# A change to a kernel

A Trainium2 kernel in raw Bass. Each change is traced through the code before it is run; then its result is given, and at the end why.

## The inputs

From the reference program:

~~~python
D_MODEL = 1024
BATCH = 1
SEQ = 256
DEPTH = 2
HEAD_DIM = 64
N_MIXERS = 2
DSW_GROUPS = ((128, 1), (512, 4), (2048, 16))
DSW_N_GROUPS = len(DSW_GROUPS)
DSW_HEADS_PER_GROUP = D_MODEL // (2 * HEAD_DIM)
DSW_HEADS = DSW_N_GROUPS * DSW_HEADS_PER_GROUP
DSW_OUT_WIDTH = DSW_HEADS_PER_GROUP * HEAD_DIM
MOBA_HEADS = D_MODEL // HEAD_DIM
MOBA_BLOCK = 256
MOBA_TOPK = 3
MOBA_Q_CHUNK = 32
D_FF = 4 * D_MODEL
REL_BUCKETS = 32
REL_MAX_DISTANCE = 2048
BIAS_HEADS = max(DSW_HEADS, MOBA_HEADS)
N_A_LAYERS = (DEPTH + 1) // 2
N_B_LAYERS = DEPTH // 2
EPS = 1e-6
NEG = -1e30
SCALE = HEAD_DIM ** -0.5
CTX_LEN = 256
GRID_W = 64
ROPE_THETA = 10000.0
QBLK = 128
A_HEADS = (D_MODEL // 2) // HEAD_DIM
A_KV_HEADS = A_HEADS // 4
A_WIDTH = A_HEADS * HEAD_DIM
B_WIDTH = D_MODEL - A_WIDTH
CONV_WIDTH = 31
AB_IN = A_WIDTH + 2 * A_KV_HEADS * HEAD_DIM + 2 * B_WIDTH
C_HEADS = (D_MODEL // 2) // HEAD_DIM
C_KV_HEADS = C_HEADS // 4
C_WIDTH = C_HEADS * HEAD_DIM
WINDOW = 128
def setup_inputs(seed=0):
    out = dict(first_inputs(seed))
    for name, value in second_inputs(seed + 1).items():
        if name != "x":
            out[name + "_2"] = value
    return out
def setup_inputs(seed=0):
    import zlib
    import numpy as np
    out = dict(_drawn_inputs(seed))
    spreads = {}
    factors = {'norm_mix': 4.647,
     'norm_ffn': 3.232,
     'a_q_gain': 8.0,
     'a_k_gain': 8.0,
     'b_q_gain': 8.0,
     'b_k_gain': 8.0,
     'ctx_2': 3.723,
     'mod_b_2': 2.802,
     'ln1_g_2': 8.0,
     'ln2_g_2': 5.759,
     'q_norm_a_2': 8.0,
     'k_norm_a_2': 8.0,
     'conv_b_2': 8.0,
     'conv_ln_g_2': 8.0,
     'conv_ln_b_2': 8.0,
     'q_norm_c_2': 8.0,
     'k_norm_c_2': 22.826,
     'sink_c_2': 8.0,
     'pool_scale_2': 8.0,
     'rt_grp_b_2': 8.0,
     'rt_exp_b_2': 8.0}
    for name, (base, spread) in spreads.items():
        noise = np.random.default_rng([zlib.crc32(name.encode()), seed]).standard_normal(out[name].shape)
        drawn = base * np.exp(spread * noise) if base else spread * noise
        out[name] = jnp.asarray(drawn.astype(out[name].dtype))
    for name, factor in factors.items():
        out[name] = (out[name] * factor).astype(out[name].dtype)
    return out
~~~

## The kernel

This version passes the check below. Parts that the changes do not touch are left out, as marked.

~~~python
from contextlib import ExitStack
import numpy as np
import concourse.bass as bass
from concourse import mybir
def Record(**fields):
    return type("Record", (), fields)
F32, I32, U32 = mybir.dt.float32, mybir.dt.int32, mybir.dt.uint32
ALU, ACT, AX = mybir.AluOpType, mybir.ActivationFunctionType, mybir.AxisListType.X
P = 128
D = 1024
KD = D // P
SEQ = CTX = 256
HD = 64
SCALE = HD ** -0.5
EPS = 1e-6
NEG = -1e30
BANK = 512
# ... lines 18 to 29 left out
EG, EPG = 4, 8
# ... lines 31 to 122 left out
    def tiles(self, n, trips=1):
# ... lines 124 to 133 left out
class Count:
    def __init__(self, eng, sem, start=0):
        self.eng, self.sem, self.n = eng, sem, start
# ... lines 137 to 139 left out
    def wait(self):
        self.eng.wait_ge(self.sem, self.n)
def build(nc, ins, out):
    ctx = ExitStack()
    with ctx:
# ... lines 145 to 163 left out
        hx = sb("hx", [P, 2, D])
        xn = sb("xn", [P, 2, D])
# ... lines 166 to 178 left out
        PS = ctx.enter_context(nc.psum_tensor("PS", [P, 8, BANK], F32))
# ... lines 180 to 182 left out
        ident = C("ident")
        def area(off, *shape):
            n = int(np.prod(shape))
            assert off + n <= ARENA, (off, n)
            a = arena[:, off:off + n]
            if len(shape) == 2:
                return a.rearrange("p (a b) -> p a b", a=shape[0])
            if len(shape) == 3:
                return a.rearrange("p (a b c) -> p a b c", a=shape[0], b=shape[1])
            return a
        XT = area(0, KD, SEQ + CTX)
# ... lines 194 to 202 left out
        tokens_d = dram("tokens_d", (SEQ + CTX, D))
        rows_d = dram("rows_d", (SEQ + CTX, 4, D))
        mod_d = dram("mod_d", (2, 2, 6 * D))
        R = Ring()
# ... lines 207 to 230 left out
        T_cd, T_cdo = R.tiles(3), R.tiles(2)
# ... lines 232 to 234 left out
        def use(tile, i=0):
            return i * tile.per + tile.first
        def tile_full(eng, tile, i=0):
            eng.wait_ge(full[tile.slot], (use(tile, i) + 1) * 16)
        def tile_used(eng, tile, i=0):
# ... lines 240 to 245 left out
        def norm_stage(src, dst, gain, shift, ready, bank=0, col=0, spare=None):
            s, b = shared("norm", squares=2, root=2, norm=2, turned=4, out_act=4, out_dve=4)
            return Record(src=src, dst=dst, gain=gain, shift=shift, ready=ready, s=s, b=b, bank=bank,
                           squares=[xn[:, t] if spare is None else spare for t in range(2)],
                           total=small[:, col:col + 2], root=small[:, col + 4:col + 6],
                           inverse=small[:, col + 6:col + 8],
                           turned=(s.turned, b.turned + 4),
                           done=[(s.out_act, b.out_act + 4), (s.out_dve, b.out_dve + 4)],
                           read=[(s.norm, b.norm + 2), (s.squares, b.squares + 2)])
        def raw_norm_stage(src, gain, added, order, banks, col, inverse_col):
            rooted = int(order is BY_TOKENS)
            s, b = shared("norm", squares=2, root=rooted, norm=rooted, turned=4, out_act=2, out_dve=2)
            return Record(src=src, gain=gain, added=added, order=order, banks=banks, s=s, b=b,
                          total=small[:, col:col + 2], eps2=small[:, col + 2:col + 4], root=small[:, col + 4:col + 6],
                          inverse=small[:, inverse_col:inverse_col + 2],
# ... lines 261 to 263 left out
        def own_steps(dve):
            return counts.setdefault("own", Count(dve, s_own))
        def at(eng, *events):
            for s, v in events:
                eng.wait_ge(s, v)
        def pe_norm(pe, n):
            for t in range(2):
                pe.wait_ge(n.s.norm, n.b.norm + t + 1)
                for k in range(KD):
                    col = (k % 2) * SEQ + t * P
                    mm = pe.transpose(PS[:, n.bank + k // 2, col:col + P], xn[:, t, k * P:(k + 1) * P], ident)
                    if t == 1 and k % 2:
                        mm.then_inc(n.s.turned, 1)
        def pe_raw_turn(pe, n, i):
# ... lines 278 to 282 left out
            mm.then_inc(n.s.turned, 1)
        def act_raw_out(act, n, i):
            t, h = n.order[i]
            act.wait_ge(n.s.turned, n.b.turned + i + 1)
# ... lines 287 to 289 left out
            out.then_inc(n.s.out_act, 1)
        def dve_raw_out(dve, n, i):
            t, h = n.order[i]
            dve.wait_ge(n.s.turned, n.b.turned + i + 1)
            dve.tensor_tensor(XL[:, 4 * h:4 * h + 4, t * P:(t + 1) * P],
                              PS[:, n.banks[i], :].rearrange("p (k t) -> p k t", k=4),
                              n.gain[:, 4 * h:4 * h + 4].unsqueeze(2).to_broadcast([P, 4, P]), ALU.mult)\
               .then_inc(n.s.out_dve, 1)
        def act_raw_square(act, n, t):
            for h in range(2):
                at(act, *n.added(t, h))
            act.activation(xn[:, t], n.src[:, t], ACT.Square, accum_out=n.total[:, t:t + 1]).then_inc(n.s.squares, 1)
        def act_raw_root(act, n):
            act.wait_ge(n.s.squares, n.b.squares + 2)
            root(act, n.root, n.total, D).then_inc(n.s.root, 1)
        def dve_raw_scales(dve, n):
            dve.wait_ge(n.s.root, n.b.root + 1)
            own = own_steps(dve)
            own(dve.tensor_scalar(n.eps2, n.total, EPS / D, EPS * EPS, ALU.mult, ALU.add))
            dve.reciprocal(n.inverse, n.root).then_inc(n.s.norm, 1)
            own.wait()
        def dve_raw_square_inverse(dve, n):
            dve.wait_ge(n.s.squares, n.b.squares + 2)
            own = own_steps(dve)
            own(dve.tensor_scalar(n.eps2, n.total, 1.0 / D, EPS, ALU.mult, ALU.add))
            own.wait()
            own(dve.reciprocal(n.inverse, n.eps2))
            own.wait()
        def pe_awake(pe, bank, n):
            for _ in range(n):
                pe.matmul(PS[:, bank, :], ones, const[:, 0:BANK], start=True, stop=True)
        def root(act, dst, total, n, eps=None):
# ... lines 322 to 324 left out
        def act_norm_sums(act, n, tiles=(0, 1)):
# ... lines 326 to 329 left out
        def act_norm_sum(act, n, t):
            act.activation(n.squares[t], n.src[:, t], ACT.Square, accum_out=n.total[:, t:t + 1])\
               .then_inc(n.s.squares, 1)
            act.wait_ge(n.s.squares, n.b.squares + t + 1)
            root(act, n.root[:, t:t + 1], n.total[:, t:t + 1], D).then_inc(n.s.root, 1)
        def act_norm(act, n, table_ready=()):
            act_norm_sums(act, n)
            at(act, *table_ready)
            norm_out(act, n, 0)
        def dve_norm_rows(dve, n):
            own = own_steps(dve)
            at(dve, *n.ready)
            for t in range(2):
                dve.wait_ge(n.s.root, n.b.root + t + 1)
                own(dve.reciprocal(n.inverse[:, t:t + 1], n.root[:, t:t + 1]))
                own.wait()
                dve.tensor_scalar(xn[:, t], n.src[:, t], n.inverse[:, t:t + 1], None, ALU.mult)\
                   .then_inc(n.s.norm, 1)
        def dve_norm(dve, n, between=None):
            dve_norm_rows(dve, n)
# ... lines 350 to 355 stand in the diff
                    eng.wait_ge(n.s.turned, n.b.turned + k // 2 + 1)
                src, dst = PS[:, n.bank + k // 2, (k % 2) * SEQ:(k % 2 + 1) * SEQ], n.dst[:, k, :]
                g, b = n.gain[:, k:k + 1], None if n.shift is None else n.shift[:, k:k + 1]
                if half == 0:
                    if b is None:
                        eng.activation(dst, src, ACT.Copy, scale=g).then_inc(n.s.out_act, 1)
                    else:
                        eng.activation(dst, src, ACT.Identity, scale=g, bias=b).then_inc(n.s.out_act, 1)
                elif b is None:
                    eng.tensor_scalar(dst, src, g, None, ALU.mult).then_inc(n.s.out_dve, 1)
                else:
                    eng.tensor_scalar(dst, src, g, b, ALU.mult, ALU.add).then_inc(n.s.out_dve, 1)
        def qkv_stage(src, units, normed, squares, rotated=None, hold=False, raw=None, halves=None):
            n = sum(bool(w.qk) for w in units)
            released = 0 if hold else len({id(w.tile) for w in units})
            s, b = shared("heads", product=len(units) - released, square=n, sum=n,
                          root=n, norm=n, turned=n, out=n, value=sum(w.v is not None for w in units))
# ... lines 373 to 395 left out
        def heads(n, dst, gain=None, rope=None, dup=1):
# ... lines 397 to 427 left out
        def quad_stage(raw, single, quads, dst_of, normed, squares, buffers, sums, mixed, t1, t2, halves=None):
# ... lines 429 to 440 left out
            s, b0 = shared("heads", product=first + 5 * n_q, square=n_qk, sum=n_qk, root=n_qk, norm=n_qk,
                           turned=n_qk, out=n_qk, value=n_v)
# ... lines 443 to 626 left out
        def dve_head_norm(dve, q, w, own, between=None):
# ... lines 628 to 715 left out
        def dve_qkv(dve, q, between=None):
            own = own_steps(dve)
            for u, w in enumerate(q.units):
# ... lines 719 to 733 left out
                dst = q.normed[:, w.n % 3, 0:h * w.qk.dup * HD].rearrange("p (h c d) -> p h c d", c=w.qk.dup, d=HD)
# ... lines 735 to 757 left out
        def paired_attention(steps, ready, probs, turned, turned_bank, score_bank, score_bufs, out_bank, biased=True,
                             sinks=None):
# ... lines 760 to 823 left out
        def act_pairs(act, a, between=None):
            s, b0, n = a.s, a.b, len(a.steps)
            for i in range(n + 1):
                if i < n:
                    for u in range(2):
# ... lines 829 to 832 left out
                        else:
# ... lines 834 to 836 left out
                            src, scale = pair_scores(a, i, u), SCALE
# ... lines 838 to 853 left out
        def dve_pairs(dve, a, between=None):
            s, b0, n, own = a.s, a.b, len(a.steps), own_steps(dve)
# ... lines 856 to 871 left out
            def plain_tops(i):
                bank = a.score_bank(i, 0)
# ... lines 874 to 897 left out
        def proj_stage(src, units, ready, temp=None, bank=lambda u: u % 8):
            n = len(units)
            s, b = shared("project", product=n - len({id(w.tile) for w in units}),
                          gated=n * (units[0].gate is not None), added=n)
            products = 0
            for u, w in enumerate(units):
                if all(later.tile is not w.tile for later in units[u + 1:]):
                    w.done = (used[w.tile.slot], w.tile.first + 1)
                else:
                    products += 1
                    w.done = (s.product, b.product + products)
            return Record(src=src, units=units, s=s, b=b, ready=ready, done=[(s.added, b.added + n)], bank=bank,
                           temp=temp if temp is not None else xn[:, :, 0:BANK])
        def pe_proj(pe, x, first=0):
            at(pe, *x.ready)
            for u, w in enumerate(x.units):
                if u < first:
                    continue
                tile_full(pe, w.tile)
                if u >= 8:
                    pe.wait_ge(x.s.added, x.b.added + u - 7)
                for i, (k, rhs) in enumerate(w.terms):
                    mm = pe.matmul(PS[:, x.bank(u), :], x.src(k)[:, w.t * P:(w.t + 1) * P], rhs,
                                   start=(i == 0), stop=(i == len(w.terms) - 1))
                mm.then_inc(w.done[0], 1)
        def pe_proj_part(pe, x, u, first, last):
            w = x.units[u]
            tile_full(pe, w.tile)
            for i in range(first, last):
                k, rhs = w.terms[i]
                mm = pe.matmul(PS[:, x.bank(u), :], x.src(k)[:, w.t * P:(w.t + 1) * P], rhs,
                               start=(i == 0), stop=(i == len(w.terms) - 1))
            if last == len(w.terms):
                mm.then_inc(w.done[0], 1)
        def dve_proj(dve, x, units=None):
            for u, w in enumerate(x.units):
                if units is not None and u not in units:
                    continue
                gated = x.temp[:, u % 2, :]
                at(dve, w.done)
                src = PS[:, x.bank(u), :]
                if w.gate is not None:
                    dve.tensor_tensor(gated, src, w.gate, ALU.mult).then_inc(x.s.gated, 1)
                    dve.wait_ge(x.s.gated, x.b.gated + u + 1)
                    src = gated
                dve.tensor_tensor(w.res, w.res, src, ALU.add).then_inc(x.s.added, 1)
# ... lines 944 to 1137 left out
        def paired_steps(pairs, groups, k_pair0, v, bias_of, ready_of, out):
            steps = []
            for p in range(pairs):
                for t in range(2):
                    scores, values, keys = [], [[], []], P * (t + 1)
                    for g in range(groups):
                        c = g * GH // 2 + p
                        for u in range(2):
                            half = slice(u * HD, (u + 1) * HD)
                            scores.append((u, g * keys, qkT[half, c, t * P:(t + 1) * P], qkT[half, k_pair0 + c, 0:keys]))
                            values[u] += [v[:, kt, (2 * c + u) * HD:(2 * c + u + 1) * HD] for kt in range(t + 1)]
                    steps.append(Record(scores=scores, values=values, width=groups * keys,
                                         bias=[bias_of(p, u)[:, :, SEQ - keys:SEQ] for u in range(2)],
# ... lines 1151 to 1196 left out
        def pe_logits(pe, m, tiles):
            pe.wait_ge(m.s.weights, m.b.weights + 64)
            for t in tiles:
                for k in range(KD):
                    mm = pe.matmul(PS[:, 4, t * (EG + NE):(t + 1) * (EG + NE)], XT[:, k, t * P:(t + 1) * P],
                                   m.rw[:, k, :], start=(k == 0), stop=(k == KD - 1))
            mm.then_inc(m.s.logits, 1)
# ... lines 1204 to 1207 left out
        def mid_ready(eng, tile):
            if tile.slot is None:
                eng.wait_ge(tile.loaded, tile.loaded_at)
            else:
                tile_full(eng, tile)
        def mid_done(tile):
            return tile.done if tile.slot is None else used[tile.slot]
        def mid_used(eng, tile):
            if tile.slot is None:
# ... lines 1217 to 1231 stand in the diff
            for t in range(T):
                mm = pe.matmul(PS[:, 5, (t + 1) * NE:(T + 1) * NE].rearrange("p (t e) -> p t e", e=NE), ones,
                               m.picked[:, t:t + 1, :].to_broadcast([P, T - t, NE]), start=False, stop=(t == T - 1))
            mm.then_inc(s.rank, 1)
            def slot_ids(marks, first, width):
                for half in range(2):
                    for n in range(2 * T):
                        mm = pe.matmul(PS[half * CAP:(half + 1) * CAP, 7, first:first + width], m.slot_hot[:, n, :],
                                       marks[:, n, :], start=(n == 0), stop=(n == 2 * T - 1))
# ... lines 1241 to 1247 stand in the diff
                                   Xg[0:CAP, u, :].rearrange("p (m k) -> p k m", k=KD)[:, k, :],
                                   ident[0:CAP, 0:CAP], start=True, stop=True, is_transpose=k > 0)
                mm.then_inc(done, 1)
# ... lines 1251 to 1259 left out
            def turn_h(done):
                for k in range(4):
                    mm = pe.matmul(PS[:, 6, k * CAP:(k + 1) * CAP],
                                   hid[CAP:P, :].rearrange("p (m k) -> p k m", k=4)[:, k, :], ident[CAP:P, CAP:P],
# ... lines 1264 to 1344 left out
                    pe.wait_ge(o.step, i * STEPS + Y_COPIED)
        def combine_order(T):
# ... lines 1347 to 1359 stand in the diff
                               accum_out=m.gsum[:, t:t + 1]).then_inc(s.group_exp, 1)
            act.wait_ge(s.expert_gap, b0.expert_gap + 1)
            act.activation(m.ratio, m.gap, ACT.Exp).then_inc(s.expert_exp, 1)
# ... lines 1363 to 1369 left out
            def x_out(u, done):
                act.copy(XgT[:, u, :], PS[:, 4 + u, :]).then_inc(done, 1)
            def swish_gate(u, done):
                act.activation(swish[CAP:P, :], PS[0:CAP, u, :], ACT.Silu).then_inc(done, 1)
            def y_out(u, done):
                act.copy(Yo[:, u, :], PS[:, 2 + u, :]).then_inc(done, 1)
# ... lines 1376 to 1427 left out
            for n, t in enumerate(combine_order(T)):
                act.wait_ge(s.fetched[n], (b0.fetched0, b0.fetched2)[n // 2] + 16)
                act.activation(fetched[:, n, 0, :], fetched[:, n, 0, :], ACT.Copy, scale=m.wts[:, 0, t:t + 1])\
                   .then_inc(s.weighted, 1)
        def dve_moe(dve, m, first=None, after=None):
            s, b0, T, n = m.s, m.b, m.tiles, 2 * m.tiles
            step = own_steps(dve)
            def do(ins):
                step(ins)
                step.wait()
# ... lines 1438 to 1440 left out
                return a.to_broadcast(shape)
            def flat(a):
# ... lines 1443 to 1449 stand in the diff
            groups, shape = m.logits[:, :, 0:EG], [P, T, EG]
            do(dve.tensor_reduce(m.gtop, groups, AX, ALU.max))
            do(dve.tensor_tensor(m.gmark, groups, over(m.gtop, shape, 2), ALU.is_equal))
# ... lines 1453 to 1456 left out
            do(dve.scalar_tensor_tensor(m.masked, m.masked, NEG, m.logits[:, :, EG:], ALU.mult, ALU.add))
# ... lines 1458 to 1465 left out
            dve.tensor_scalar(m.ngtop, m.gtop, -1.0, None, ALU.mult).then_inc(s.group_top, 1)
            dve.tensor_tensor(m.gap, m.etop[:, :, 1], m.etop[:, :, 0], ALU.subtract).then_inc(s.expert_gap, 1)
# ... lines 1468 to 1488 left out
                row_done(dve.tensor_scalar(m.row[:, first:last], PS[:, 7, first:last], -2.0, C("half"),
                                           ALU.mult, ALU.add))
# ... lines 1491 to 1525 left out
            def weights():
                dve.wait_ge(s.expert_exp, b0.expert_exp + 1)
                dve.wait_ge(s.group_exp, b0.group_exp + T)
# ... lines 1529 to 1673 left out
        def shift_of(l, j, which):
            c = l * 96 + j * 48 + 24 * which
            return modT[:, c:c + KD]
        def gain_of(l, j, which):
            c = ((l * 2 + j) * 2 + which) * KD
            return modg[:, c:c + KD]
        second = [Record(l=l) for l in range(2)]
        for L in second:
            l = L.l
            L.s, L.b = shared("layer", rope_loaded=48, rope_ready=6, gate1=16 * (2 - l), gate2=16 * (2 - l))
        s_mod = sems("mod", "rows turned copied gain")
        s_cx = sem("ctx_loaded")
        mod_ready = [(s_mod.copied, 1), (s_mod.gain, 4)]
        L = second[0]
        L.nc = norm_stage(cx, XT[:, :, SEQ:SEQ + CTX], gain_of(0, 1, 0), shift_of(0, 1, 0),
                          [(s_cx, 16)] + mod_ready)
        L.nx = norm_stage(hx, XT[:, :, 0:SEQ], gain_of(0, 0, 0), shift_of(0, 0, 0), f_b.done + mod_ready)
        Tq, Tk = T_ab[0:2]
        def attention_units(Tq, Tk, q_tiles, k_tiles, qg, kg):
            us = []
            for t in q_tiles:
                rope = (rope_tab[:, 0, 0, t * HD:(t + 1) * HD], rope_tab[:, 0, 1, t * HD:(t + 1) * HD]) if t < 2 else None
                us.append(unit(Tq, t, qk=heads(8, qT2[:, :, t * P:(t + 1) * P], rope=rope,
                                               gain=None if rope else vcol(qg))))
            for t in k_tiles:
                rope = (rope_tab[:, 1, 0, t * HD:(t + 1) * HD], rope_tab[:, 1, 1, t * HD:(t + 1) * HD]) if t < 2 else None
                us.append(unit(Tk, t, width=256, qk=heads(2, kT2[:, :, t * P:(t + 1) * P], rope=rope, dup=2,
                                                          gain=None if rope else vcol(kg)), v=v2[:, t, :], v_src=P))
            return us
        L.qc = qkv_stage(XT, attention_units(Tq, Tk, (2, 3), (2, 3), "q_norm_a_2", "k_norm_a_2"), hold=True, **rope_bufs)
        L.q = qkv_stage(XT, attention_units(Tq, Tk, (0, 1), (0, 1), "q_norm_a_2", "k_norm_a_2"), **rope_bufs)
        def grouped_steps(tiles, out, keys_of, bias_of=None):
            steps = []
            for p in range(4):
                kv = p // 2
                for t in range(tiles):
                    k0, k1 = keys_of(t)
                    halves = [slice(u * HD, (u + 1) * HD) for u in range(2)]
                    steps.append(Record(
# ... lines 1713 to 1715 left out
                        bias=[bias_of(t)] * 2 if bias_of else None, bias_ready=[]))
# ... lines 1717 to 1732 left out
        s_conv = sems("conv", "w_rows w_turned w_ready taps diagonal product evicted part pooled mean centred squared var root inverse scaled out")
        CONV_PE, CONV_POOL, CONV_DVE = 3, 2, 2
        parts = [modacc[:, 2, :], modacc[:, 3, :], modbias[:, :]]
        DIAGS = 2 * D // P
        diags = xn[:, :, :].rearrange("p a (n c) -> p (a n) c", c=P)
        glu_done = [(s_glu.out, 8)]
        conv_done = [(s_conv.taps, 2 * CONV_DVE * TAPS), (s_conv.evicted, 1), (s_conv.pooled, TAPS - 1)]
        L.at = second_attention(grouped_steps(4, ot_ab, lambda t: (0, 512) if t < 2 else (SEQ, SEQ + CTX)),
                                L.qc.done + L.q.done + glu_done, 6, biased=False)
        def out_units(T, *groups):
# ... lines 1743 to 1754 stand in the diff
                          spare=area(12544, D))
        pooled_in = area(7168, 2, BANK)
        units = attention_units(T_cd[0], T_cd[1], (0, 1), (0, 1, 2, 3), "q_norm_c_2", "k_norm_c_2")
        units += [unit(T_cd[2], t, v=pooled_in[:, t, :]) for t in range(2)]
        L.q = qkv_stage(XT, units, **rope_bufs)
# ... lines 1760 to 1762 left out
        pooled = xn[:, :, :].rearrange("p a b -> p (a b)")[:, 0:4 * SEQ].rearrange("p (a b) -> p a b", a=4)
        MT1 = area(4096, 8, SEQ)
        s_band = sems("band", "loaded table weights sinks")
        s_pool = sems("pool", "mean out")
        pool_steps, pool_base = shared("quads", mixed=1, copied=1)
        sinks = small[:, 128:144].rearrange("p (s h) -> p s h", s=2)
        s_nsinks = sem("sinks_negated")
        L.at = second_attention(
# ... lines 1771 to 1778 stand in the diff
        hid = area(4608, BANK)
        hidT = area(12288, 4, CAP)
        Yo = area(12544, 2, BANK)
        token_rows = area(6144, 2, D)
# ... lines 1783 to 1786 left out
        spare_pieces = (
            dict(gate_a=always_free,
                 down_a=[(area(0, 4, D), 0)],
                 gate_b=[(modacc[:, :, :], 0), (xn[:, :, :].rearrange("p a (b c) -> p (a b) c", c=BANK), 4)],
                 up_b=[(eighths(16576, 4), 0), (eighths(10240, 4), 4)]),
            dict(gate_a=[(eighths(8192, 4), 0), (eighths(15616, 4), 4)],
                 up_a=always_free,
                 down_a=[(area(0, 4, D), 0)],
                 gate_b=[(modacc[:, :, :], 0), (xn[:, :, :].rearrange("p a (b c) -> p (a b) c", c=BANK), 4)],
                 up_b=[(eighths(17664, 3), 0), (modbias[:, :].rearrange("p (a b) -> p a b", a=1), 3),
                       (eighths(10240, 4), 4)]))
        def moe_stage(l, tiles, T):
            m = Record(l=l, tiles=tiles, T=T, over=blocks_most(tiles * P) - NE)
# ... lines 1800 to 1812 stand in the diff
            m.spare = {}
            for n, part in enumerate([p for p in ("gate_a", "up_a", "down_a", "gate_b", "up_b") if p in spare_pieces[l]]):
# ... lines 1815 to 1822 left out
            m.s.token_stored = (m.s.token_stored0, m.s.token_stored1)
# ... lines 1824 to 1849 left out
        moes = [moe_stage(0, 4, T_moe[0]),
# ... lines 1851 to 1863 left out
        for name, row in VEC.items():
# ... lines 1865 to 1876 left out
        def vector_loads(eng, loaded, which):
            for dst, src in vector_rows[which]:
                eng.dma_start(dst, src).then_inc(loaded, 16)
        def expert(w, l, e, k):
            return w[l, bass.ds(e, 1), :, :].rearrange("a (p k) n -> p (a k) n", k=k)
        def spare_source(part):
            name, half = part.split("_")
# ... lines 1884 to 1886 left out
        def spare_load(eng, m, part, *which):
# ... lines 1888 to 1890 left out
            for n in which:
                piece, first = tile.pieces[n]
                eng.dma_start(piece, src[:, first:first + piece.shape[1], :]).then_inc(tile.loaded, 16)
# ... lines 1894 to 2002 left out
        def _(pe):
# ... lines 2004 to 2029 left out
            def turn_mod(l, bank):
                pe.wait_ge(s_mod.rows, 16 * (l + 1))
                pe.transpose(PS[:, bank, 0:96], modrows[0:96, l, :], ident[0:96, 0:96]).then_inc(s_mod.turned, 1)
# ... lines 2033 to 2101 left out
            for u in range(2):
                pe_proj_part(pe, L0.pr, u, 0, 4)
# ... lines 2104 to 2107 left out
            for u in range(2, 6):
                pe_proj_part(pe, L0.pr, u, 0, 4)
            pe.wait_ge(s_conv.out, 4)
            for u in range(6):
# ... lines 2112 to 2125 stand in the diff
            at(pe, *L1.nx.done)
            pe_qkv(pe, L1.q)
            at(pe, *L1.q.done)
            pe_pairs(pe, L1.at)
            at(pe, *L1.at.done)
            at(pe, (s_band.table, 16), (s_band.weights, 16))
# ... lines 2132 to 2136 left out
            mm.then_inc(s_pool.mean, 1)
            pe.wait_ge(pool_steps.copied, pool_base.copied + 1)
            for g in range(4):
# ... lines 2140 to 2151 stand in the diff
            vector_loads(act, s_vfirst, slice(0, 1))
            vector_loads(act, s_vrows, slice(1, N_VACT))
            act.dma_start(diag, ins["shape_diag"]).then_inc(s_diag, 16)
# ... lines 2155 to 2214 left out
            def pool_parts(first, last):
                for k in range(first, min(last, TAPS)):
                    src = glu[:, CONV_POOL, :, k:k + SEQ]
                    if k == 0:
                        act.activation(conv[:, CONV_POOL], src, ACT.Identity, bias=vcol("conv_b_2", CONV_POOL),
                                       scale=convw[:, CONV_POOL, 0:1]).then_inc(s_conv.part, 1)
# ... lines 2221 to 2223 left out
                    act.activation(parts[k % len(parts)].rearrange("p (s t) -> p s t", s=2), src, ACT.Copy,
                                   scale=convw[:, CONV_POOL, k:k + 1]).then_inc(s_conv.part, 1)
# ... lines 2226 to 2231 left out
            act.activation(conv2[:, CONV_PE, :], PS[:, 7, :], ACT.Identity, bias=vcol("conv_b_2", CONV_PE))\
# ... lines 2233 to 2237 left out
            root(act, conv_sq[:, 1, :], PS[:, 7, :], BANK).then_inc(s_conv.root, 1)
            for c in range(4):
                act.wait_ge(s_conv.scaled, c + 1)
                act.activation(MT[:, 4 + c, :], conv2[:, c, :], ACT.Silu, bias=vcol("conv_ln_b_2", c),
                               scale=vcol("conv_ln_g_2", c)).then_inc(s_conv.out, 1)
            at(act, (s_mod.turned, 2), (s_conv.pooled, TAPS - 1), *L0.at.done)
            spare_load(act, moes[0], "gate_a", 0)
            spare_load(act, moes[0], "gate_b", 0)
            spare_load(act, moes[0], "up_b", 0)
# ... lines 2247 to 2254 stand in the diff
            act_norm_sum(act, L1.nx, 0)
            norm_out(act, L1.nc, 0)
            act_norm_sums(act, L1.nx, tiles=(1,))
# ... lines 2258 to 2260 left out
            act.wait_ge(s_pool.mean, 1)
            act.copy(pooled.rearrange("p a b -> p (a b)"), PS[:, 0:2, :].rearrange("p a b -> p (a b)"))\
               .then_inc(pool_steps.copied, 1)
            act.wait_ge(pool_steps.mixed, pool_base.mixed + 1)
            for g in range(4):
                act.activation(MT1[:, 4 + g, :], PS[:, 2 + g // 2, (g % 2) * SEQ:(g % 2 + 1) * SEQ], ACT.Copy,
                               scale=vcol("pool_scale_2", g)).then_inc(s_pool.out, 1)
            at(act, *L1.at.done)
            spare_load(act, moes[1], "up_a", 0, 1)
            spare_load(act, moes[1], "gate_b", 0)
# ... lines 2271 to 2278 stand in the diff
            dve.memset(silu_c[:, :, :], 0.0).then_inc(s_set, 1)
            dve.memset(ones, 1.0).then_inc(s_set, 1)
# ... lines 2281 to 2295 left out
            own = own_steps(dve)
# ... lines 2297 to 2311 left out
            def modulation(l, bank):
                dve.wait_ge(s_mod.turned, l + 1)
                dve.tensor_copy(modT[:, l * 96:(l + 1) * 96], PS[:, bank, 0:96]).then_inc(s_mod.copied, 1)
                dve.wait_ge(s_mod.copied, l + 1)
                for j in range(2):
                    for which in range(2):
                        sc = l * 96 + j * 48 + 24 * which + 8
                        dve.scalar_tensor_tensor(gain_of(l, j, which), modT[:, sc:sc + KD], 1.0,
                                                 vcol(("ln1_g_2", "ln2_g_2")[which], l * KD, KD), ALU.add, ALU.mult)\
                           .then_inc(s_mod.gain, 1)
# ... lines 2322 to 2342 left out
            def rope_tables(L):
                dve.wait_ge(L.s.rope_loaded, L.b.rope_loaded + 48)
                for v in range(2):
                    gain = rope_gain[:, v, :]
                    tab = rope_tab[:, v, 0, :].rearrange("p (t d) -> p t d", t=2)
                    dve.tensor_tensor(tab, rope_src[:, 0, :].rearrange("p (t d) -> p t d", t=2),
                                      gain.unsqueeze(1).to_broadcast([P, 2, HD]), ALU.mult).then_inc(L.s.rope_ready, 1)
                    tab = rope_tab[:, v, 1, :].rearrange("p (t d) -> p t d", t=2)
                    src = rope_src[:, 1, :].rearrange("p (t d) -> p t d", t=2)
                    for a, b in ((0, HD // 2), (HD // 2, 0)):
                        dve.tensor_tensor(tab[:, :, a:a + HD // 2], src[:, :, a:a + HD // 2],
                                          gain[:, b:b + HD // 2].unsqueeze(1).to_broadcast([P, 2, HD // 2]),
                                          ALU.mult).then_inc(L.s.rope_ready, 1)
# ... lines 2356 to 2371 left out
            def tap(n):
                stream, k, c = 1 - n // (CONV_DVE * TAPS), n // CONV_DVE % TAPS, n % CONV_DVE
                src, dst = glu[:, c, stream, k:k + SEQ], conv[:, c, stream, :]
# ... lines 2375 to 2407 left out
            dve.wait_ge(s_conv.root, 1)
            dve.reciprocal(conv_sq[:, 2, :], conv_sq[:, 1, :]).then_inc(s_conv.inverse, 1)
            dve.wait_ge(s_conv.inverse, 1)
# ... lines 2411 to 2413 left out
            dve.wait_ge(L0.s.gate1, L0.b.gate1 + 32)
            dve_proj(dve, L0.pr, range(4))
# ... lines 2416 to 2424 stand in the diff
            dve_moe(dve, moes[0], first=lambda: rope_tables(L1), after=norms_beside)
            at(dve, L1.nc.turned)
# ... lines 2427 to 2430 left out
            at(dve, L1.nx.turned)
            dve_qkv(dve, L1.q)
            dve.wait_ge(s_band.sinks, 16)
            dve.tensor_scalar(sinks[:, 1, :], sinks[:, 0, :], -1.0, None, ALU.mult).then_inc(s_nsinks, 1)
# ... lines 2435 to 2443 stand in the diff
            vector_loads(pool, s_vrows_pool, slice(N_VACT, N_VLOADS))
            pool.wait_ge(s_bsb, 2)
            def bias_store(rows, dst):
                for first in range(0, dst.shape[0], 8):
                    src = bass.AP(tensor=rows.tensor, offset=rows.offset + first * ARENA + P - 1,
                                  ap=[[ARENA, 8], [-1, P], [1, SEQ]])
                    pool.dma_start(dst[first:first + 8], src).then_inc(s_bd, 16)
# ... lines 2451 to 2455 left out
            def bias_load_b(half):
                pool.dma_start(bias_bufs_b[half], bias_b[8 * half:8 * half + 8].rearrange("h p k -> p h k"))\
                    .then_inc(s_bias[half], 16)
# ... lines 2459 to 2481 left out
            def rope_loads(L, q_name, k_name):
                pool.dma_start(rope_src.rearrange("p a b -> p (a b)"), ins["shape_rope"]).then_inc(L.s.rope_loaded, 16)
                for v, name in enumerate((q_name, k_name)):
                    pool.dma_start(rope_gain[:, v, :], ins[name][0:1, :].to_broadcast([P, HD]))\
                        .then_inc(L.s.rope_loaded, 16)
            def gate_loads(L, which, streams, sem):
                c = slice((3 * which + 2) * D, (3 * which + 3) * D)
                for j in range(streams):
                    pool.dma_start(gates[:, j, :], mod_d[L.l, j:j + 1, c].to_broadcast([P, D])).then_inc(sem, 16)
# ... lines 2491 to 2512 left out
            pool.dma_start(pool_w, ins["pool_w_2"][0].rearrange("g c d -> c g d")).then_inc(s_band.weights, 16)
# ... lines 2514 to 2525 left out
    arrays.update(shape_table=table, shape_diag=diag, shape_rope=rope, shape_window=window, shape_pool=band)
    ins = {name: nc.dram_tensor(name, a.shape, mybir.dt.from_np(a.dtype), kind="ExternalInput").ap()
           for name, a in arrays.items()}
# ... lines 2529 to 2531 left out
~~~

## The check

Each version is built for the chip and then run in the instruction-level simulator with its race detector on. The run must end, and the outputs must be finite and agree with the reference within bounds. A version can fail by a data race, a semaphore race, a deadlock, NaN or inf, wrong values, a read of memory that it has not written, or a refusal by the build. The simulator fills memory that was never written with NaN and refuses most reads of bytes that still belong to an earlier tile.

## Change 1, to the kernel above

~~~diff
--- before.py
+++ after.py
@@ -350,6 +350,37 @@
             if between:
                 between()
             norm_out(dve, n, 1)
+        def tile_done(n, t):
+            return [(n.s.out_act, n.b.out_act + 2 * (t + 1)), (n.s.out_dve, n.b.out_dve + 2 * (t + 1))]
+        def pe_norm_tile(pe, n, t):
+            pe.wait_ge(n.s.norm, n.b.norm + t + 1)
+            if t:
+                at(pe, *tile_done(n, t - 1))
+            for k in range(KD):
+                mm = pe.transpose(PS[:, n.bank + k // 4, (k % 4) * P:(k % 4 + 1) * P], xn[:, t, k * P:(k + 1) * P], ident)
+                if k % 4 == 3:
+                    mm.then_inc(n.s.turned, 1)
+        def act_norm_tile(act, n, t):
+            at(act, *n.tile_ready[t])
+            act_norm_sum(act, n, t)
+        def dve_norm_tile(dve, n, t):
+            own = own_steps(dve)
+            dve.wait_ge(n.s.root, n.b.root + t + 1)
+            own(dve.reciprocal(n.inverse[:, t:t + 1], n.root[:, t:t + 1]))
+            own.wait()
+            dve.tensor_scalar(xn[:, t], n.src[:, t], n.inverse[:, t:t + 1], None, ALU.mult).then_inc(n.s.norm, 1)
+        def norm_tile_out(eng, n, t, half):
+            eng.wait_ge(n.s.turned, n.b.turned + 2 * t + half + 1)
+            for i in range(4):
+                k = 4 * half + i
+                src, dst = PS[:, n.bank + half, i * P:(i + 1) * P], n.dst[:, k, t * P:(t + 1) * P]
+                g, b = n.gain[:, k:k + 1], n.shift[:, k:k + 1]
+                if half == 0:
+                    ins = eng.activation(dst, src, ACT.Identity, scale=g, bias=b)
+                else:
+                    ins = eng.tensor_scalar(dst, src, g, b, ALU.mult, ALU.add)
+                if i % 2:
+                    ins.then_inc((n.s.out_act, n.s.out_dve)[half], 1)
         def norm_out(eng, n, half):
             for k in range(4 * half, 4 * half + 4):
                 if k % 2 == 0:
@@ -1217,15 +1248,22 @@
                 eng.wait_ge(tile.done, tile.done_at)
             else:
                 tile_used(eng, tile)
+        def pe_token(pe, m, n):
+            t, bank = m.token_order[n], m.token_banks[n % 2]
+            if n >= 2:
+                pe.wait_ge(m.s.token_copied, m.b.token_copied + n - 1)
+            for k in range(KD):
+                mm = pe.transpose(PS[:, bank + k // 4, (k % 4) * P:(k % 4 + 1) * P], XT[:, k, t * P:(t + 1) * P], ident)
+            mm.then_inc(m.s.token_turned, 1)
+        def act_token(act, m, n):
+            s, t, bank = m.s, m.token_order[n], m.token_banks[n % 2]
+            act.wait_ge(s.token_turned, m.b.token_turned + n + 1)
+            row = (xn, token_rows)[t // 2][:, t % 2, :]
+            act.copy(row, PS[:, bank:bank + 2, :].rearrange("p a b -> p (a b)")).then_inc(s.token_copied, 1)
+            act.wait_ge(s.token_copied, m.b.token_copied + n + 1)
+            act.dma_start(tokens_d[t * P:(t + 1) * P, :], row).then_inc(s.token_stored[t % 2], 16)
         def pe_moe(pe, m):
             s, b0, T = m.s, m.b, m.tiles
-            for t in range(T):
-                if t >= 2:
-                    pe.wait_ge(s.token_copied, b0.token_copied + t - 1)
-                for k in range(KD):
-                    mm = pe.transpose(PS[:, 2 * (t % 2) + k // 4, (k % 4) * P:(k % 4 + 1) * P],
-                                      XT[:, k, t * P:(t + 1) * P], ident)
-                mm.then_inc(s.token_turned, 1)
             pe.wait_ge(s.picked, b0.picked + 1)
             pe.matmul(PS[:, 5, 0:(T + 1) * NE], C("before"), m.picked.rearrange("p t e -> p (t e)"),
                       start=True, stop=False)
@@ -1241,7 +1279,7 @@
                     mm.then_inc(s.ids, 1)
             pe.wait_ge(s.placed, b0.placed + 1)
             slot_ids(m.hot_token.rearrange("p j t e -> p (j t) e"), 0, NE)
-            at(pe, (s.token_copied, T))
+            at(pe, (s.token_copied, b0.token_copied + T))
             def turn_x(u, done):
                 for k in range(KD):
                     mm = pe.matmul(PS[:, 4 + u, k * CAP:(k + 1) * CAP],
@@ -1347,13 +1385,6 @@
             return (2, 3, 0, 1)[4 - T:] if T == 4 else (0, 1)
         def act_moe(act, m):
             s, b0, T = m.s, m.b, m.tiles
-            for t in range(T):
-                act.wait_ge(s.token_turned, b0.token_turned + t + 1)
-                row = (xn, token_rows)[t // 2][:, t % 2, :]
-                act.copy(row, PS[:, 2 * (t % 2):2 * (t % 2) + 2, :].rearrange("p a b -> p (a b)"))\
-                   .then_inc(s.token_copied, 1)
-                act.wait_ge(s.token_copied, b0.token_copied + t + 1)
-                act.dma_start(tokens_d[t * P:(t + 1) * P, :], row).then_inc(s.token_stored[t % 2], 16)
             act.wait_ge(s.group_top, b0.group_top + 1)
             for t in range(T):
                 act.activation(m.gexp[:, t, :], m.logits[:, t, 0:EG], ACT.Exp, bias=m.ngtop[:, t:t + 1],
@@ -1443,7 +1474,7 @@
                 return a.rearrange("p a b -> p (a b)")
             dve.memset(Xg[0:CAP], 0.0).then_inc(s.cleared, 1)
             do(dve.memset(m.picked[:, T, :], 0.0))
-            dve.wait_ge(s.logits, b0.logits + T // 2)
+            dve.wait_ge(s.logits, b0.logits + T)
             dve.wait_ge(s.weights, b0.weights + 64)
             do(dve.tensor_tensor(m.logits, PS[:, 4, 0:T * (EG + NE)].rearrange("p (t e) -> p t e", t=T),
                                  over(m.rb, [P, T, EG + NE], 1), ALU.add))
@@ -1743,12 +1774,13 @@
             return [Record(tile=T[h], t=t, terms=[(k, w8(T[h])[:, k, :]) for k in range(8)],
                             res=(hx, cx)[t // 2][:, t % 2, h * BANK:(h + 1) * BANK],
                             gate=gates[:, t // 2, h * BANK:(h + 1) * BANK])
-                    for tiles in groups for h in range(2) for t in tiles]
+                    for tiles in groups for t in tiles for h in range(2)]
         L.pr = proj_stage(lambda k: ot_ab[:, k, :] if k < 4 else MT[:, k, :], out_units(T_abo, (2, 3), (0, 1)),
                           L.at.done, temp=area(12288, 2, BANK))
         L.nc2 = norm_stage(cx, XT[:, :, SEQ:SEQ + CTX], gain_of(0, 1, 1), shift_of(0, 1, 1),
                            [(L.pr.s.added, L.pr.b.added + 4)])
         L.nx2 = norm_stage(hx, XT[:, :, 0:SEQ], gain_of(0, 0, 1), shift_of(0, 0, 1), L.pr.done)
+        L.nx2.tile_ready = [[(L.pr.s.added, L.pr.b.added + 6 + 2 * t)] for t in range(2)]
         L = second[1]
         L.nc = norm_stage(cx, XT[:, :, SEQ:SEQ + CTX], gain_of(1, 1, 0), shift_of(1, 1, 0), [])
         L.nx = norm_stage(hx, XT[:, :, 0:SEQ], gain_of(1, 0, 0), shift_of(1, 0, 0), [], bank=4, col=8,
@@ -1771,8 +1803,10 @@
             grouped_steps(2, MT1, lambda t: (0, 512), lambda t: band[:, t:t + 1, :]),
             L.q.done + [(s_band.loaded, 16), (s_nsinks, 1)], 7,
             sinks=lambda p, u, sign: sinks[:, (1 - sign) // 2, 2 * p:2 * p + 2][:, u if isinstance(u, slice) else slice(u, u + 1)])
-        L.pr = proj_stage(lambda k: MT1[:, k, :], out_units(T_cdo, (0, 1)), L.at.done + [(s_pool.out, 4)])
-        L.nx2 = norm_stage(hx, XT[:, :, 0:SEQ], gain_of(1, 0, 1), shift_of(1, 0, 1), L.pr.done)
+        L.pr = proj_stage(lambda k: MT1[:, k, :], out_units(T_cdo, (0, 1)), L.at.done + [(s_pool.out, 4)],
+                          temp=area(12288, 2, BANK))
+        L.nx2 = norm_stage(hx, XT[:, :, 0:SEQ], gain_of(1, 0, 1), shift_of(1, 0, 1), L.pr.done, bank=5)
+        L.nx2.tile_ready = [[(L.pr.s.added, L.pr.b.added + 2 + 2 * t)] for t in range(2)]
         Xg = area(4096, 2, D)
         XgT = area(6144, 2, BANK)
         swish = area(4096, BANK)
@@ -1800,13 +1834,14 @@
             m.blocks = NE + m.over
             T2, E = tiles // 2 * 16, NE // 2 * 16
             m.s, m.b = shared("moe", token_turned=tiles, token_copied=tiles, token_stored0=T2, token_stored1=T2,
-                              weights=64, logits=tiles // 2, group_top=1, group_exp=tiles, expert_gap=1, expert_exp=1,
+                              weights=64, logits=tiles, group_top=1, group_exp=tiles, expert_gap=1, expert_exp=1,
                               picked=1, rank=1, placed=2, ids=4, routed=3, row_known=2, cleared=1, gathered0=E, gathered1=E,
                               x_turned=NE, xT=NE, swish=NE, hidden=NE, h_turned=NE, hT=NE, y_copied=NE + 2,
                               y_stored0=E, y_stored1=E, stored=1, combined=tiles,
                               fetched0=16, fetched1=16, fetched2=8 * (tiles - 2), fetched3=8 * (tiles - 2),
                               weighted=tiles, weights_ready=1, spare_used=4 + l,
                               spare_loaded=16 * sum(len(pieces) for pieces in spare_pieces[l].values()))
+            m.token_order, m.token_banks = (((0, 2, 1, 3), (2, 0)), ((0, 1), (0, 2)))[l]
             m.o = sems(f"over{l}", "full down_full down gathered step y_stored")
             m.done = [(m.s.combined, m.b.combined + tiles)]
             all_loaded = m.b.spare_loaded + 16 * sum(len(pieces) for pieces in spare_pieces[l].values())
@@ -2112,14 +2147,21 @@
                 pe_proj_part(pe, L0.pr, u, 4, 8)
             at(pe, *L0.nc2.ready)
             pe_norm(pe, L0.nc2)
-            for u in range(6, 8):
-                pe_proj_part(pe, L0.pr, u, 0, 8)
+            pe_proj_part(pe, L0.pr, 6, 0, 8)
             at(pe, *L0.nc2.done)
+            pe_norm_tile(pe, L0.nx2, 0)
+            pe_proj_part(pe, L0.pr, 7, 0, 8)
             pe.wait_ge(L0.pr.s.added, L0.pr.b.added + 5)
-            pe_logits(pe, moes[0], (2, 3))
-            pe_norm(pe, L0.nx2)
+            at(pe, *tile_done(L0.nx2, 0))
+            pe_logits(pe, moes[0], (0,))
+            pe_token(pe, moes[0], 0)
+            pe_logits(pe, moes[0], (2,))
+            pe_norm_tile(pe, L0.nx2, 1)
+            pe_logits(pe, moes[0], (3,))
             at(pe, *L0.nx2.done)
-            pe_logits(pe, moes[0], (0, 1))
+            pe_logits(pe, moes[0], (1,))
+            for n in range(1, 4):
+                pe_token(pe, moes[0], n)
             pe_moe(pe, moes[0])
             pe_norm(pe, L1.nc)
             pe_norm(pe, L1.nx)
@@ -2140,12 +2182,20 @@
                 mm = pe.matmul(PS[:, 2 + g // 2, (g % 2) * SEQ:(g % 2 + 1) * SEQ], pool_w[:, g, :], pooled[:, g, :],
                                start=True, stop=True)
             mm.then_inc(pool_steps.mixed, 1)
-            pe_proj(pe, L1.pr)
-            at(pe, *L1.pr.done)
-            pe_awake(pe, 7, 3)
-            pe_norm(pe, L1.nx2)
+            at(pe, *L1.pr.ready)
+            for u in range(3):
+                pe_proj_part(pe, L1.pr, u, 0, 8)
+            pe_norm_tile(pe, L1.nx2, 0)
+            pe_proj_part(pe, L1.pr, 3, 0, 8)
+            at(pe, *tile_done(L1.nx2, 0))
+            pe_logits(pe, moes[1], (0,))
+            pe_token(pe, moes[1], 0)
+            pe_awake(pe, 7, 2)
+            pe_norm_tile(pe, L1.nx2, 1)
+            pe_awake(pe, 7, 1)
             at(pe, *L1.nx2.done)
-            pe_logits(pe, moes[1], (0, 1))
+            pe_logits(pe, moes[1], (1,))
+            pe_token(pe, moes[1], 1)
             pe_moe(pe, moes[1])
         @block.scalar
         def _(act):
@@ -2247,8 +2297,14 @@
             act_root_table(act)
             act_norm(act, L0.nc2)
             at(act, L0.nc2.turned)
-            act_norm(act, L0.nx2)
+            act_norm_tile(act, L0.nx2, 0)
+            norm_tile_out(act, L0.nx2, 0, 0)
+            act_norm_tile(act, L0.nx2, 1)
             spare_load(act, moes[0], "up_b", 1)
+            act_token(act, moes[0], 0)
+            norm_tile_out(act, L0.nx2, 1, 0)
+            for n in range(1, 4):
+                act_token(act, moes[0], n)
             act_moe(act, moes[0])
             act_norm_sums(act, L1.nc)
             act.wait_ge(moes[0].s.combined, moes[0].b.combined + 3)
@@ -2271,8 +2327,13 @@
             spare_load(act, moes[1], "gate_a", 0, 1)
             spare_load(act, moes[1], "up_b", 0, 1)
             act_root_table(act)
-            act_norm(act, L1.nx2)
+            act_norm_tile(act, L1.nx2, 0)
+            norm_tile_out(act, L1.nx2, 0, 0)
+            act_norm_tile(act, L1.nx2, 1)
             spare_load(act, moes[1], "up_b", 2)
+            act_token(act, moes[1], 0)
+            norm_tile_out(act, L1.nx2, 1, 0)
+            act_token(act, moes[1], 1)
             act_moe(act, moes[1])
         @block.vector
         def _(dve):
@@ -2416,9 +2477,13 @@
             dve_norm_rows(dve, L0.nc2)
             dve_proj(dve, L0.pr, range(4, 6))
             norm_out(dve, L0.nc2, 1)
-            dve_proj(dve, L0.pr, range(6, 8))
             at(dve, L0.nc2.turned)
-            dve_norm(dve, L0.nx2)
+            dve_norm_tile(dve, L0.nx2, 0)
+            dve_proj(dve, L0.pr, (6,))
+            norm_tile_out(dve, L0.nx2, 0, 1)
+            dve_proj(dve, L0.pr, (7,))
+            dve_norm_tile(dve, L0.nx2, 1)
+            norm_tile_out(dve, L0.nx2, 1, 1)
             def norms_beside(n):
                 if n == 2:
                     dve_norm_rows(dve, L1.nc)
@@ -2435,9 +2500,13 @@
             dve.wait_ge(s_nsinks, 1)
             dve_pairs(dve, L1.at)
             dve.wait_ge(L1.s.gate1, L1.b.gate1 + 16)
-            dve_proj(dve, L1.pr)
-            at(dve, *L1.pr.done)
-            dve_norm(dve, L1.nx2)
+            dve_proj(dve, L1.pr, range(2))
+            dve_norm_tile(dve, L1.nx2, 0)
+            dve_proj(dve, L1.pr, (2,))
+            norm_tile_out(dve, L1.nx2, 0, 1)
+            dve_proj(dve, L1.pr, (3,))
+            dve_norm_tile(dve, L1.nx2, 1)
+            norm_tile_out(dve, L1.nx2, 1, 1)
             dve_moe(dve, moes[1])
         @block.gpsimd
         def _(pool):
~~~

### Trace

1. Hunks in order.
- New helpers `tile_done`, `pe_norm_tile`, `act_norm_tile`, `dve_norm_tile`, `norm_tile_out`: a per-tile norm using two PSUM banks instead of four.
- `pe_token`/`act_token` replace the token loops of `pe_moe`/`act_moe`, with `token_order` and `token_banks`.
- The `token_copied` wait gains its base.
- The logits count goes from T//2 to T.
- `out_units` swaps its loops, so t is outer and h inner.
- `tile_ready` is added for both layers.
- L1.pr temp moves from `xn` to `area(12288, 2, BANK)`; L1.nx2 moves to bank 5.
- The PE, ACT and DVE schedules of both layers are interleaved by tile.

2. Unit order. L0 is now u0,u1 = t2; u2,u3 = t3; u4,u5 = t0; u6,u7 = t1, with h = u%2. `w.done`: u6 is the last of T[0] and u7 the last of T[1], so both use `used[slot]`; u0..u5 take products 1..6. `product=n - 2` gives 6. L1 has u0,u1 as products 1 and 2, and u2,u3 as the used ones. PE finishes the units in index order, so DVE's waits name the right unit. `nc2.ready` is added+4, which is exactly t2 and t3. `tile_ready` in L0 is 6 and 8, covering hx t0 and then t1; in L1 it is 2 and 4. The counts agree.

3. Does interleaving h need two weight tiles at once? Yes, u0 and u1 need T[0] and T[1]. The old L0 order already started T[1] at u2, while u4 still needed T[0]. L1 newly needs both `T_cdo` tiles live. The ring body is left out; `T_cd` units show three tiles of one `R.tiles` call in use, but not their slots. Nothing printed makes this block.

4. L0 norm tile 0. PE has passed `nc2.done`, so banks 0-3 are read out. It waits for norm+1 and writes banks 0 (k 0..3) and 1 (k 4..7), with turned +1 and +2. ACT half 0 waits 2*0+0+1 = 1 and reads bank 0; DVE half 1 waits 2 and reads bank 1. Each increments on i=1 and i=3, so 2 per tile and 4 in all, matching `out_act`/`out_dve` 4. Tile 1 gives turned 3 and 4. ACT reading bank 0 while PE fills bank 1 touches different banks, and the Trainium skill's PSUM page puts collisions at bank × quadrant. No conflict here.

5. Are the `xn` writes ordered? ACT's square into xn[:,0] follows `at(act, L0.nc2.turned)`. DVE then overwrites it after root+1. PE reads it after norm+1. The token-0 copy into xn[:,0] waits for token_turned+1, attached to a transpose issued after those reads; matmuls complete in order, as the Trainium skill's TensorE page says. ACT squares tile 1 into xn[:,1], disjoint from token 0. Token 1 in xn[:,1] comes at n=2, after `pe_norm_tile` 1. These accesses are all ordered.

6. L0 deadlock walk. PE does u6, `nc2.done`, then norm tile 0, which needs DVE's norm, ACT's root and added+6. DVE has run u4,u5, whose products PE finished before. DVE then takes u6, tile-0 half 1 and u7; PE issues u7 right after norm tile 0. ACT does tile-0 output, then waits added+8, met by u7. PE waits added+5 and `tile_done(0)`, both reachable. ACT's token 0 waits on PE token 0, which does not depend on ACT's tile-1 output. The later `nx2.done` needs ACT's tile-1 output, after token 0 and `pe_norm_tile` 1. No cycle.

7. L0 banks for logits and tokens. Logits use bank 4; u4's PSUM read ends before added+5. Each tile's group runs start to stop before the next opens in bank 4, so a bit clear cannot cut an open sum. Increments are four single-tile calls, and DVE waits for T = 4. Token n=0 (t 0) uses banks 2,3, free since `nc2.done`. n=1 (t 2) uses banks 0,1 after `nx2.done`. n=2 (t 1) uses 2,3 after token_copied+1; n=3 (t 3) uses 0,1 after token_copied+2. XT of t0 is complete by `tile_done(0)`, t2 and t3 by `nc2.done`, t1 by `nx2.done`. Reads match writes.

8. Does logits(0) before tile 1 expose DVE's old bank reads? u5, u6 and u7 sit in banks 5, 6 and 7, none written until `pe_moe`, which waits `picked`. DVE issues that after u7. This place is sound.

9. L1 banks. Units use 0-3 after `L1.pr.ready`, which holds `s_pool.out` 4 and the attention's done. Norm tiles use 5,6, logits 4, awake 7. Token 0 writes banks 0,1: u0,u1 were read by added+2, which ACT waits before root, DVE's norm and PE's tile 0. Token 1 writes 2,3: u2,u3 are read by added+4, behind norm tile 1 and `nx2.done`. Tile 1 rewrites 5,6 after `tile_done(0)`. Awake in bank 7 follows attention's end through `pr.ready`, and nothing printed reads bank 7 until the slot ids. No collision appears.

10. L1 deadlock walk. PE does u0,u1,u2, then waits norm+1; DVE needs only u0,u1 for added+2, and ACT's root follows. DVE's u2 is already produced, tile-0 half 1 is turned, and u3 comes after PE's tile 0. ACT tile 1 waits added+4. PE token 0 needs `tile_done(0)` and weights+64. The router-weight loads are in left-out lines; L0's logits had them before nx2, and L1's gating cannot be seen. The printed chain has no cycle.

11. New L1 temp, 12288..13312. Earlier occupants include the moe-0 `hidT` at 12288..12544 and `Yo` at 12544..13568, then the L1.nx squares `spare=area(12544,D)`, these before attention. Loads issued at attention's end touch 8192-10240, 15616-17664, 17664-19200 and 10240-12288, plus modacc and modbias, among others. 10240 + 4*512 = 12288 ends exactly at the temp. MT1 ends at 6144. First temp write follows a PE product, itself after `L.at.done`. Both operands of the add are SBUF, the multiply has one PSUM input; legal. Why moved: xn[:,0] is squared by ACT while u2 runs, so leaving temp there would clash; the move removes that. `pooled` in xn[:,0] was read by PE before `s_pool.out`.

12. Does DVE's u2 write clash with ACT's square of hx[:,0]? u2,u3 write hx[:,1]; the tile norm reads hx[:,0]. Disjoint. Similarly in L0, u6,u7 write hx[:,1].

13. Small columns and early loads. Root and inverse columns are per tile; reuse from nc2 follows its `turned`, after DVE's reciprocals. `up_b` piece at 10240 now issues after added+8 (L0) or added+4 (L1) was waited, so all projection reads have ended. `down_a` lands on XT; its wait is left out. In both layers the last token_turned now follows every logits, as before. If an unseen wait used half the logits count it would be weak, but none is printed.

14. `s.token_copied, T` becomes base + T: T copies occur per stage, so the wait is reachable and stricter. `token_stored[t%2]` gets tiles/2 increments of 16 each in either order, matching T2. The new helpers share counters in stage order, each incremented by one engine.

15. Weighing: no fault is found in the printed lines. The riskiest new access is the L1 temp at 12288 beside the 10240 load, closed by `eighths(10240, 4)` ending at 12288 and by `at(pe, *L1.pr.ready)`. The early L0 token copy into xn[:,0] is closed by `act.wait_ge(s.token_turned, m.b.token_turned + n + 1)`. Residual risk lies in left-out router-weight, ring and spare waits. The forecast is a pass.

Verdict before the run: it passes the check (chance of passing: 80 in 100).

### Result

The version passed the check. It also gave the right result on a Trainium2 chip.

## Why change 1 passed

A near version failed with a data race:

~~~text
PsumBankConflict: PSUM bank conflict (core 0): PE WRITE(PS) and the earlier Activation READ(PS) both use PSUM bank 7, partitions 0-31, and nothing orders them: the earlier instruction is Activation instruction #468 and engine PE is only synchronized with Activation instructions through #464.
Prior Instruction I-6500 : ACT TensorCopy wait:S[moe_token_turned]>=4 out=[dt.float32@arena_set+7168:[[22424, 128], [1, 1024]]] in=[dt.float32@PS_set+3072:[[4096, 128], [1, 1024]]]  update:S[moe_token_copied]++1
[cut]
~~~

From that version to this one:

~~~diff
--- before.py
+++ after.py
@@ -1804,5 +1804,6 @@
             L.q.done + [(s_band.loaded, 16), (s_nsinks, 1)], 7,
             sinks=lambda p, u, sign: sinks[:, (1 - sign) // 2, 2 * p:2 * p + 2][:, u if isinstance(u, slice) else slice(u, u + 1)])
-        L.pr = proj_stage(lambda k: MT1[:, k, :], out_units(T_cdo, (0, 1)), L.at.done + [(s_pool.out, 4)])
+        L.pr = proj_stage(lambda k: MT1[:, k, :], out_units(T_cdo, (0, 1)), L.at.done + [(s_pool.out, 4)],
+                          temp=area(12288, 2, BANK))
         L.nx2 = norm_stage(hx, XT[:, :, 0:SEQ], gain_of(1, 0, 1), shift_of(1, 0, 1), L.pr.done, bank=5)
         L.nx2.tile_ready = [[(L.pr.s.added, L.pr.b.added + 2 + 2 * t)] for t in range(2)]
@@ -1841,5 +1842,5 @@
                               weighted=tiles, weights_ready=1, spare_used=4 + l,
                               spare_loaded=16 * sum(len(pieces) for pieces in spare_pieces[l].values()))
-            m.token_order, m.token_banks = (((0, 2, 1, 3), (2, 6)), ((0, 1), (0, 2)))[l]
+            m.token_order, m.token_banks = (((0, 2, 1, 3), (2, 0)), ((0, 1), (0, 2)))[l]
             m.o = sems(f"over{l}", "full down_full down gathered step y_stored")
             m.done = [(m.s.combined, m.b.combined + tiles)]
~~~

The place most easily broken is the last L0 token copy. `act_token` reads two PSUM banks, and PE goes straight on into `pe_moe`.

With `(2, 0)`, token n=3 takes `token_banks[1]`, so ACT reads banks 0 and 1. The first printed `pe_moe` writes go to bank 5 (rank) and bank 7 (`slot_ids`). Then `at(pe, (s.token_copied, b0.token_copied + T))` holds PE until all four copies have ended, before `turn_x` and the expert work that refills the low banks.

The near version had `(2, 6)`, so n=3 used banks 6 and 7. The message's read is that copy: `token_turned` >= 4, `PS_set+3072` = 6 × 512 with 1024 elements, output at arena 7168, the row of t=3. PE knew Activation only through #464, and the copy is #468. The message as printed, which is cut, names no PE instruction; the write is likely `slot_ids` into `PS[..., 7, ...]`, which stands before the T wait. `picked` comes from the logits and does not wait for that copy. The other hunk moves the SBUF `temp` of `L1.pr`; it changes no PSUM bank and has no part in this message.

The rule is in the message and in the Trainium skill's PSUM page: two engines on one bank and quadrant need an order between them. That page reports hardware error `PSUM_COLLISION` for such overlaps; no chip run of the near version is shown.

The trace in hindsight. Steps 7 and 8 come nearest: they place n=3 in banks 0,1 and leave 5, 6 and 7 to `pe_moe`. Neither names the wait that guards the last token's banks; step 14 calls the T wait only "reachable and stricter" and never ties it to banks 0 and 1.

Step 11 is false where it says "Loads issued at attention's end touch" 10240-12288. In L1 that is `up_b` piece 2, issued after `act_norm_tile(act, L1.nx2, 1)`, so after added+4, as step 13 has it.

Step 11 also gives a false reason for moving the temp. DVE takes u2 only after `dve_norm_tile(dve, L1.nx2, 0)` has waited for ACT's root, so ACT's square into `xn[:,0]` has ended by then. A temp left in `xn` would instead let DVE's gated product of u2 overwrite the `xn[:,0]` rows that PE's `pe_norm_tile` transposes may still be reading.

Steps 3, 10 and 13 rested on left-out lines: ring slots, router-weight loads and the `down_a` wait. The pass settles those doubts for the checker. Step 11's extents also use the unprinted `eighths`.

To carry over. When PSUM banks are reassigned for a stage's last reads, find the next PE write to each bank and check that the wait on that read stands before it, not merely before a later write in the same function.
